# A change to a kernel

A Trainium2 kernel in Tile for eight cores. Each change is traced through the code before it is run; then its result is given, and at the end why.

## The inputs

From the reference program:

~~~python
D_MODEL = 1024
BATCH = 1
SEQ = 1024
DEPTH = 1
HEAD_DIM = 64
NSA_HEADS = 8
NSA_GROUPS = 2
NSA_REP = NSA_HEADS // NSA_GROUPS
CMP_BLOCK = 32
CMP_STRIDE = 16
CMP_HIDDEN = 256
SEL_BLOCK = 64
SEL_TOPK = 16
NSA_WINDOW = 512
NSA_QBLOCK = 128
SWA_HEADS = 8
SWA_KV_HEADS = 2
SWA_REP = SWA_HEADS // SWA_KV_HEADS
SWA_WINDOW = 128
SWA_QBLOCK = 128
D_FF = 4 * D_MODEL
NUM_BUCKETS = 32
MAX_DISTANCE = 1024
N_BIAS_HEADS = NSA_HEADS + SWA_HEADS
RMS_EPS = 1e-6
NSA_Q_DIM = NSA_HEADS * HEAD_DIM
NSA_KV_DIM = NSA_GROUPS * HEAD_DIM
SWA_Q_DIM = SWA_HEADS * HEAD_DIM
SWA_KV_DIM = SWA_KV_HEADS * HEAD_DIM
IN_SIZES = (NSA_Q_DIM,) + (NSA_KV_DIM,) * 6 + (3 * NSA_HEADS, SWA_Q_DIM, SWA_KV_DIM, SWA_KV_DIM, D_MODEL, D_MODEL)
IN_DIM = int(sum(IN_SIZES))
IN_OFFSETS = tuple(int(o) for o in np.cumsum(IN_SIZES)[:-1])
kernel_name = 'hybrid_nsa_swa_sink_gated_block'
_drawn_inputs = setup_float32
def setup_float32(seed: int = 0) -> dict:
    key = jax.random.key(0)
    ks = jax.random.split(key, 20)
    nrm = lambda k, shape, scale: jax.random.normal(k, shape, jnp.float32) * scale
    gain = lambda k: 1.0 + nrm(k, (DEPTH, D_MODEL), 0.05)
    cin = CMP_BLOCK * HEAD_DIM
    return {
        'x': nrm(ks[0], (BATCH, SEQ, D_MODEL), 1.0),
        'norm_mix_pre': gain(ks[1]),
        'norm_mix_post': gain(ks[2]),
        'norm_mlp_pre': gain(ks[3]),
        'norm_mlp_post': gain(ks[4]),
        'w_in': nrm(ks[5], (DEPTH, D_MODEL, IN_DIM), D_MODEL ** -0.5),
        'cmp_pos_k': nrm(ks[6], (DEPTH, CMP_BLOCK, HEAD_DIM), 0.5),
        'cmp_w1_k': nrm(ks[7], (DEPTH, cin, CMP_HIDDEN), cin ** -0.5),
        'cmp_w2_k': nrm(ks[8], (DEPTH, CMP_HIDDEN, HEAD_DIM), CMP_HIDDEN ** -0.5),
        'cmp_pos_v': nrm(ks[9], (DEPTH, CMP_BLOCK, HEAD_DIM), 0.5),
        'cmp_w1_v': nrm(ks[10], (DEPTH, cin, CMP_HIDDEN), cin ** -0.5),
        'cmp_w2_v': nrm(ks[11], (DEPTH, CMP_HIDDEN, HEAD_DIM), CMP_HIDDEN ** -0.5),
        'attn_sinks': nrm(ks[12], (DEPTH, SWA_HEADS), 0.5),
        'rel_bias': nrm(ks[13], (NUM_BUCKETS, N_BIAS_HEADS), 0.5),
        'w_up_nsa': nrm(ks[14], (DEPTH, NSA_Q_DIM, D_MODEL), NSA_Q_DIM ** -0.5),
        'w_up_swa': nrm(ks[15], (DEPTH, SWA_Q_DIM, D_MODEL), SWA_Q_DIM ** -0.5),
        'w_out': nrm(ks[16], (DEPTH, D_MODEL, D_MODEL), D_MODEL ** -0.5),
        'w_mlp_in': nrm(ks[17], (DEPTH, D_MODEL, D_FF), D_MODEL ** -0.5),
        'w_mlp_out': nrm(ks[18], (DEPTH, D_FF, D_MODEL), D_FF ** -0.5),
    }
def setup_float32(seed=0):
    import zlib
    import numpy as np
    out = dict(_drawn_inputs(seed))
    spreads = {}
    factors = {'attn_sinks': 8.0}
    for name, (base, spread) in spreads.items():
        noise = np.random.default_rng([zlib.crc32(name.encode()), seed]).standard_normal(out[name].shape)
        drawn = base * np.exp(spread * noise) if base else spread * noise
        out[name] = jnp.asarray(drawn.astype(out[name].dtype))
    for name, factor in factors.items():
        out[name] = (out[name] * factor).astype(out[name].dtype)
    return out
def setup_inputs():
    return {k: jnp.asarray(v).astype(jnp.bfloat16) for k, v in setup_float32(0).items()}
~~~

## The kernel

This version passes the check below. Parts that the changes do not touch are left out, as marked.

~~~python
import ml_dtypes
import numpy as np
from contextlib import ExitStack
import concourse.bass as bass
from concourse import mybir
from concourse.libnrt import (
    TRN2_NUM_CORES_PER_NODE,
    PhysicalAddress,
    get_dma_mask_from_physical,
    logical_to_physical_core_id,
)
BF = mybir.dt.bfloat16
F32 = mybir.dt.float32
ACT = mybir.ActivationFunctionType
ALU = mybir.AluOpType
AX = mybir.AxisListType
GROUPS = [list(range(8))]
EPS = 1e-6
MASKED = -1e30
DEN_MIN, DEN_MAX, BIAS_MAX = 1e-12, 1e20, 40.0
ALL_IN_RANGE = 128 * 32 + 32 * 16
GUARD_ENGINES = (mybir.EngineType.PE, mybir.EngineType.Activation, mybir.EngineType.DVE)
BRANCHES = ("win", "swa", "cmp", "slc")
OFF_Q, OFF_KV, OFF_GN, OFF_QS, OFF_GA, OFF_GB = 0, 512, 1280, 1304, 2072, 3096
BUCKET_STARTS = list(range(16)) + [16, 21, 27, 35, 46, 59, 77, 99, 128, 166, 216, 280, 363, 470, 609, 790]
def input_shard_spec():
    return {
        "x": (None, ("core_a", "core_b", "hbm"), None),
        "w_up_nsa": (None, None, "hbm"),
        "w_up_swa": (None, None, "hbm"),
        "w_out": (None, "hbm", None),
        "w_mlp_in": (None, None, "hbm"),
        "w_mlp_out": (None, "hbm", None),
    }
def bucket(d):
    return int(np.searchsorted(np.asarray(BUCKET_STARTS), d, side="right") - 1)
# ... lines 37 to 53 left out
def cmp_mask():
    n = np.arange(64)[:, None]
    i = np.arange(514)[None, :]
    return ((i >= 8 * n + 16) & (n < 63)).astype(ml_dtypes.bfloat16)
def bcast(ap, n):
    return ap.unsqueeze(len(ap.shape)).to_broadcast(list(ap.shape) + [n])
def core_of_rank(arm, rank):
    logical = arm.logical - arm.logical % 8 + rank
    return logical_to_physical_core_id(logical % TRN2_NUM_CORES_PER_NODE, arm.node_id_4 & 1, trn_type="TRN2")
def kernel(tc, ins, outs):
# ... lines 64 to 78 left out
    with es:
# ... lines 80 to 85 left out
        dp = es.enter_context(tc.tile_pool(name="dp", bufs=1, space=bass.MemoryType.DRAM))
        e1 = ExitStack()
        bank = [e1.enter_context(tc.tile_pool(name="pbank", bufs=8, space=bass.MemoryType.PSUM))]
        def bank_tile(shape, dtype, name):
            return bank[0].tile(shape, dtype, name=name, tag="bank")
        def after(d, e):
            tc.add_manual_dep(d.ins, e.ins.name, mybir.DependencyInfo(mybir.DependencyClass.Sync, mybir.DependencyReason.DATA),
                              reason="keep the DMA queues short")
        class Exchange:
            def __init__(self, outs, sems):
                self.outs = [o[:] for o in outs]
                self.cm = tc.collective(replica_groups=GROUPS, shared_outs=self.outs, sems=sems)
                self.cc = self.cm.__enter__()
                self.free = list(self.cc.sems)
            def close(self):
                self.cm.__exit__(None, None, None)
            def gather(self, dst, src):
                sem = self.free.pop(0)
                inc = self.cc.remote_dma_broadcast_einops(dst, src, remote_sem=sem, repeat="R p f -> S p R f")
                self.cc.wait_inc(sem, inc, acquire=[dst])
            def scatter(self, dst, src):
                sem = self.free.pop(0)
                inc = self.cc.remote_dma_broadcast_einops(dst, src, remote_sem=sem, rearrange="R p S f -> S p R f")
                self.cc.wait_inc(sem, inc, acquire=[dst])
            def tell_entered(self, token):
                sem = self.free.pop(0)
                told = self.cc.remote_sem_update_broadcast(sem).ins
                self.told = (sem, told.remote_sem_inc(), token)
            def wait_entered(self):
                sem, inc, token = self.told
                self.cc.wait_inc(sem, inc, acquire=[token[:]])
            def swap_with_partner(self, dst, src):
                sem = self.free.pop(0)
                engines = set()
                for arm in tc.SwitchCoreId([mybir.EngineType.Pool], n=128):
                    me, peer = arm.pa.phys, core_of_rank(arm, arm.logical % 8 ^ 1)
                    mask = get_dma_mask_from_physical(me, peer)
                    to = PhysicalAddress.from_phys(peer)
                    self.cc.remote_dma(dst, src, remote_sem=sem, pid=to.pnc, routing_id=to.rid, dma_engine_mask=mask)
                    engines.add(bin(mask).count("1"))
                assert len(engines) == 1, engines
                self.cc.wait_inc(sem, engines.pop(), acquire=[dst])
            def send_to_rank0(self, dsts, srcs):
                def mask(arm, rank):
                    return get_dma_mask_from_physical(core_of_rank(arm, rank), core_of_rank(arm, 0))
# ... lines 131 to 141 left out
        up_ = cp.tile([128, 8, 128], BF, name="up_")
        kvA = al.tile([128, 8, 520], BF, name="kvA")
        kvB = al.tile([128, 8, 520], BF, name="kvB")
        qr = al.tile([128, 8, 128], BF, name="qr")
        hr = al.tile([128, 8, 70], F32, name="hr")
        hT = al.tile([128, 8, 64], BF, name="hT")
        orT = cp.tile([128, 8, 256], BF, name="orT")
        first = Exchange([up_, kvA, kvB, qr, hr, hT, orT], 7)
        xt = cp.tile([128, 1024], BF, name="xt")
# ... lines 151 to 153 left out
        ident = cp.tile([128, 128], BF, name="ident")
        g_.dma_start(out=ident[:], in_=c_ident[:, :])
        gpre = al.tile([8, 128], BF, name="gpre")
        gpre2 = al.tile([8, 128], BF, name="gpre2")
        sy.dma_start(out=gpre[:], in_=ins["norm_mix_pre"][0].rearrange("(k p) -> k p", p=128))
        oh = al.tile([33, 2, 896], BF, name="oh")
        sy.dma_start(out=oh[:], in_=c_oh[bass.ds(half, 1)].rearrange("o b h c -> b (o h) c"))
        tab = al.tile([33, 16], BF, name="tab")
        v.memset(tab[32:33], MASKED)
        g_.dma_start(out=tab[0:32], in_=ins["rel_bias"][:, :])
        wA, wB = (al.tile([128, 8, 256], BF, name=nm) for nm in ("wA", "wB"))
        wQ = al.tile([128, 8, 512], BF, name="wQ")
# ... lines 166 to 169 left out
        wgn = al.tile([128, 8, 24], BF, name="wgn")
        later.append(sy.dma_start(out=wgn[:], in_=w_in_k[:, :, OFF_GN:OFF_GN + 24]))
        w1 = al.tile([128, 2, 2, 2, 256], BF, name="w1")
        pos = al.tile([32, 2, 2, 64], BF, name="pos")
        w2 = al.tile([128, 2, 2, 64], BF, name="w2")
        misc = al.tile([128, 644], BF, name="misc")
        flip, mask = misc[:, 0:128], misc[0:64, 128:642]
        later.append(sy.dma_start(out=misc[:], in_=c_misc[:, :]))
        def w1_dmas():
            for ty, nm in enumerate(("k", "v")):
                w1d = ins["cmp_w1_" + nm][0].rearrange("(m o d) h -> d m o h", m=4, d=64)
                for g in range(2):
                    sy.dma_start(out=w1[64 * g:64 * g + 64, ty].rearrange("d a i h -> d (a i) h").unsqueeze(2), in_=w1d[:, :, bass.ds(pid, 1), :])
        sinks = al.tile([128, 8], BF, name="sinks")
        lkv = [al.tile([128, 520], BF, name=f"lkv{i}") for i in range(2)]
        for loc in lkv:
            g_.memset(loc[:, 256:520], 1.0)
        hb = al.tile([128, 8, 70], F32, name="hb")
        g_.memset(hb[:, :, 63], 0.0)
        vc = al.tile([64, 132], BF, name="vc")
        g_.memset(vc[:], 1.0)
        qz = [[al.tile([128, 4, 2, 64], BF, name=f"q{i}{g}") for g in range(2)] for i in range(2)]
# ... lines 192 to 194 left out
        epst = cp.tile([128, 2], F32, name="epst")
        v.memset(epst[:, 0:1], EPS)
        v.memset(epst[:, 1:2], 4 * EPS)
        warm = cp.tile([128, 1], F32, name="warm")
        s.activation(warm[:], epst[:, 0:1], ACT.Sqrt)
        def rstd_of(ssq, scale, name, e=0):
            r = cp.tile([128, 1], F32, name=name)
            s.activation(r[:], ssq[:], ACT.Sqrt, bias=epst[:, e:e + 1], scale=scale)
            ri = cp.tile([128, 1], F32, name=name + "i")
            v.reciprocal(ri[:], r[:])
            return ri
        def square_sum(src, name):
            sq = cp.tile([128, 2], F32, name=name + "2")
            s.activation(junk[:, 0:512], src[:, 0:512], ACT.Square, accum_out=sq[:, 0:1])
            v.scalar_tensor_tensor(junk[:, 512:1024], src[:, 512:1024], 1.0, src[:, 512:1024], op0=ALU.mult, op1=ALU.mult, accum_out=sq[:, 1:2])
            sm = cp.tile([128, 1], F32, name=name)
            v.tensor_tensor(sm[:], sq[:, 0:1], sq[:, 1:2], op=ALU.add)
            return sm
        def scaled_rows(dst, src, r):
            v.tensor_scalar(dst[:, 0:640], src[:, 0:640], r[:], None, op0=ALU.mult)
            s.activation(dst[:, 640:1024], src[:, 640:1024], ACT.Copy, scale=r[:])
        def transposed_scaled(src, gcol, dst):
            tps = []
            for lo, hi in ((0, 5), (5, 8)):
                tp = bank_tile([128, 5, 128], BF, "tp")
                for k in range(lo, hi):
                    t.transpose(tp[:, k - lo, :], src[:, k * 128:(k + 1) * 128], ident[:])
                tps.append(tp)
            d = v.tensor_tensor(dst[:, 0:5], tps[0][:], bcast(gT[:, gcol:gcol + 5], 128), op=ALU.mult)
            for k in range(5, 8):
                s.activation(dst[:, k], tps[1][:, k - 5], ACT.Copy, scale=gT[:, gcol + k:gcol + k + 1])
            return d
        zero = cp.tile([128, 512], BF, name="zero")
        v.memset(zero[:], 0.0)
        def keep_warm(n):
            for _ in range(n):
                ps = bank_tile([128, 512], F32, "idle")
                t.matmul(ps[:], zero[:, 0:128], zero[:], start=True, stop=True)
        keep_warm(11)
        junk = cp.tile([128, 1024], BF, name="junk")
        rs0 = rstd_of(square_sum(xt, "ss"), 1.0 / 1024, "rs0")
        gT = cp.tile([128, 16], F32, name="gT")
        etm = al.tile([33, 4], BF, name="etm")
# ... lines 238 to 247 left out
        un = cp.tile([128, 1024], BF, name="un")
        scaled_rows(un, xt, rs0)
        v.tensor_copy(out=gT[:, 0:8], in_=gp_ps[:, 0:8])
        uo = cp.tile([128, 8, 128], BF, name="uo")
# ... lines 252 to 261 left out
        fsb = al.tile([2, 2, 896], BF, name="fsb")
# ... lines 263 to 266 left out
        fd = dp.tile([2, 2, 896], BF, name="fd")
        sy.dma_start(out=fd[:], in_=fsb[:])
        fda = fd[:]
        hank = al.tile([128, 2, 832], BF, name="hank")
# ... lines 271 to 274 left out
        sel = al.tile([128, 2, 8], BF, name="sel")
# ... lines 276 to 278 left out
        def kv_banks():
            return [bank_tile([128, 2, 128], F32, "kvp") for _ in range(2)]
        def kv_matmuls(ps, w, q):
            for k in range(8):
                t.matmul(ps[0][:, q], w[:, k, 0:128], uu[q][:, k, :], start=(k == 0 and q == 0), stop=(k == 7), skip_group_check=True)
            for k in range(8):
                t.matmul(ps[1][:, q], uu[q][:, k, :], w[:, k, 128:256], start=(k == 0 and q == 0), stop=(k == 7), skip_group_check=True)
        def kv_out(ps, i, every):
            loc = lkv[i]
            s.activation(loc[:, 0:256].rearrange("p (t c) -> p t c", t=2), ps[0][:], ACT.Copy)
            d = v.tensor_copy(out=loc[:, 256:520].rearrange("p (t c) -> p t c", t=2)[:, :, 2:130], in_=ps[1][:])
            first.gather(every[:], loc[:])
            return d
        def q_matmuls(q):
            for k4 in range(2):
                for r in range(4):
                    wr = wQ[:].rearrange("p k (g r d) -> p k g r d", g=2, r=4)[:, :, :, r, :]
                    for k in range(4 * k4, 4 * k4 + 4):
                        for g in range(2):
                            t.matmul(qp[r % 2][64 * g:64 * g + 64, r // 2, q, :], wr[:, k, g], uu[q][:, k, :],
                                     start=(k == 0 and q == 0 and r < 2), stop=(k == 7), skip_group_check=True)
# ... lines 300 to 302 left out
        def positions():
            for ty in range(2):
                v.tensor_copy(out=pos[:, ty, 1], in_=pos[:, ty, 0])
                t.transpose(pos_ps[:, ty], pos[:, ty].rearrange("o g d -> o (g d)"), ident[0:32, 0:32])
            posT = al.tile([128, 2, 32], F32, name="posT")
            v.tensor_copy(out=posT[:], in_=pos_ps[:])
            posc = al.tile([128, 2, 2, 2], F32, name="posc")
            v.tensor_copy(out=posc[:].rearrange("p y a i -> p y (a i)").unsqueeze(3), in_=posT[:].rearrange("p y (m o) -> p y m o", m=4)[:, :, :, bass.ds(pid, 1)])
            return posc
# ... lines 312 to 315 left out
        qsrc = al.tile([128, 4, 2, 2, 64], BF, name="qsrc")
# ... lines 317 to 329 left out
        def key_tile(hi, kt):
            return 2 * (kt // 2) + hi, (kt % 2) ^ hi
        def k_of(kvx, hi, kt):
            r, q = key_tile(hi, kt)
            return kvx[:, r, 128 * q:128 * q + 128]
        def v_of(kvx, hi, kt, g):
            r, q = key_tile(hi, kt)
            o = 256 + 132 * q + 1 + 65 * g
            return kvx[:, r, o:o + 65]
# ... lines 339 to 345 left out
        ebs = al.tile([128, 2, 512], BF, name="ebs")
        ebn = al.tile([128, 2, 320], BF, name="ebn")
        ebw = al.tile([128, 2, 128], BF, name="ebw")
# ... lines 349 to 356 left out
        gnt = al.tile([24, 2, 2, 64], BF, name="gnt")
# ... lines 358 to 365 left out
        floor = al.tile([128, 4, 2, 4], F32, name="floor")
        g_.memset(floor[:], DEN_MIN)
        g_.tensor_scalar(floor[:, 2, :, 0], misc[:, 642:644][:, bass.ds(half, 1)].to_broadcast([128, 2]), -DEN_MIN, DEN_MIN, op0=ALU.mult, op1=ALU.add)
        ones = al.tile([128, 1], BF, name="ones")
        g_.memset(ones[:], 1.0)
        tok = al.tile([32, 16], BF, name="tok")
        tok2 = al.tile([32, 16], BF, name="tok2")
        tcnt = al.tile([32, 1], F32, name="tcnt")
        tcntb = al.tile([32, 1], BF, name="tcntb")
# ... lines 375 to 377 left out
        dens = al.tile([128, 4, 2, 4], F32, name="dens")
        esink = al.tile([128, 8], F32, name="esink")
# ... lines 380 to 392 left out
        xc = al.tile([128, 2, 2, 64], BF, name="xc")
        xp = al.tile([128, 2, 2, 2, 64], BF, name="xp")
        def compress_inputs():
# ... lines 396 to 400 left out
            vsel = psm.tile([128, 8, 2, 8], F32, name="vsel", tag="sm")
# ... lines 402 to 408 left out
        def hidden_partials():
            hp = [psm.tile([128, 2, 2, 64], F32, name="hp", tag="sm") for g in range(2)]
# ... lines 411 to 422 left out
        def hidden_gelu():
            h4 = al.tile([128, 4, 64], F32, name="h4")
            g_.tensor_tensor(h4[:], hr[:, 0:4, 0:64], hr[:, 4:8, 0:64], op=ALU.add)
            h2 = al.tile([128, 2, 64], F32, name="h2")
            g_.tensor_tensor(h2[:], h4[:, 0:2], h4[:, 2:4], op=ALU.add)
            hx = al.tile([128, 64], F32, name="hx")
            g_.tensor_tensor(hx[:], h2[:, 0], h2[:, 1], op=ALU.add)
            hq = al.tile([128, 64], F32, name="hq")
            g_.tensor_tensor(hq[:], hx[:], hx[:], op=ALU.mult)
            g_.tensor_scalar(hq[:], hq[:], 0.044715, 1.0, op0=ALU.mult, op1=ALU.add)
            g_.tensor_tensor(hq[:], hq[:], hx[:], op=ALU.mult)
            return hx, hq
        def hidden_out(hx, hq):
            ht_ = al.tile([128, 64], F32, name="ht_")
            s.activation(ht_[:], hq[:], ACT.Tanh, scale=0.7978845608028654)
            g_.tensor_scalar(ht_[:], ht_[:], 0.5, 0.5, op0=ALU.mult, op1=ALU.add)
            hg = al.tile([128, 64], BF, name="hg")
            g_.tensor_tensor(hg[:], ht_[:], hx[:], op=ALU.mult)
            first.gather(hT[:], hg[:])
        kcT = al.tile([128, 64], BF, name="kcT")
        def compressed_kv():
            kvc = pmm.tile([128, 2, 512], F32, name="kvc", tag="mm")
            for g in range(2):
                for ht in range(2):
                    t.matmul(kvc[64 * g:64 * g + 64, 0, 0:64], w2[:, 0, ht, :], hT[:, 4 * ht + g, :], start=(ht == 0), stop=(ht == 1), skip_group_check=True)
            for g in range(2):
                for ht in range(2):
                    t.matmul(kvc[0:64, 1, 64 * g:64 * g + 64], hT[:, 4 * ht + 2 + g, :], w2[:, 1, ht, :], start=(ht == 0 and g == 0), stop=(ht == 1), skip_group_check=True)
            v.tensor_copy(out=kcT[:], in_=kvc[:, 0, 0:64])
            v.tensor_copy(out=vc[:, 2:130], in_=kvc[0:64, 1, 0:128])
        bulk = []
        def load(dst, src, dep=None):
            d = sy.dma_start(out=dst, in_=src)
            for e in ([bulk[-2]] if len(bulk) >= 2 else []) + ([dep] if dep is not None else []):
                after(d, e)
            bulk.append(d)
        wG = [wp.tile([128, 8, 512], BF, name=f"wG{i}") for i in range(2)]
# ... lines 460 to 463 left out
        for ab, nm in ((1, "w_up_swa"), (0, "w_up_nsa")):
            wt = wp.tile([128, 4, 512], BF, name=nm)
# ... lines 466 to 469 left out
        wout = wp.tile([128, 4, 1024], BF, name="wout")
# ... lines 471 to 474 left out
        for nm in ("norm_mix_post", "norm_mlp_post"):
            gb = wp.tile([128, 1024], BF, name="gB" + nm)
# ... lines 477 to 481 left out
        for i in range(4):
            wt = wp.tile([128, 8, 512], BF, name=f"wm1_{i}")
# ... lines 484 to 488 left out
        pmm = e2.enter_context(tc.tile_pool(name="pmm", bufs=2, space=bass.MemoryType.PSUM, reuse_waits="tile"))
        pac = e2.enter_context(tc.tile_pool(name="pac", bufs=1, space=bass.MemoryType.PSUM, reuse_waits="tile"))
        psm = e2.enter_context(tc.tile_pool(name="psm", bufs=2, space=bass.MemoryType.PSUM, reuse_waits="tile"))
        gsel = al.tile([128, 3, 2, 4], F32, name="gsel")
        esel = al.tile([128, 2], F32, name="esel")
        def gate_values():
            for b in range(3):
                v.tensor_scalar(gsel[:, b], hr[:, :, 64:70].rearrange("p (k i) (g b) -> p g k i b", i=2, b=3)[:, :, :, 0, b], 0.5, 0.5, op0=ALU.mult, op1=ALU.add)
            v.tensor_copy(out=esel[:].unsqueeze(2), in_=esink[:].rearrange("p (g r) -> p g r", g=2)[:, :, bass.ds(rep, 1)])
        class Branch:
            def __init__(self, nm, gate, sink=False):
                self.nm, self.gate, self.sink = nm, gate, sink
                self.acc = None
                self.o = al.tile([128, 4, 2, 64], BF, name="o" + nm)
                self.den = dens[:, BRANCHES.index(nm)]
            def sums(self, sink_term=None):
                base = self.acc[:]
                dn = bass.AP(tensor=base.tensor, offset=base.offset, ap=[base.ap[0], [577, 2], [66, 4]])
                if self.sink:
                    v.tensor_tensor(self.den, dn, bcast(esel[:], 4) if sink_term is None else sink_term, op=ALU.add)
                else:
                    v.tensor_scalar(self.den, dn, 1e-30, None, op0=ALU.max)
            def normalize(self, cf=None):
                a4 = self.acc[:, :, 0:264].rearrange("p g (q c) -> p g q c", c=66)[:, :, :, 1:65]
                if cf is None:
                    cf = ap_.tile([128, 2, 4], F32, name="cf")[:]
                    v.reciprocal(cf, self.den)
                    if self.gate is not None:
                        v.tensor_tensor(cf, cf, gsel[:, self.gate], op=ALU.mult)
                v.tensor_tensor(self.o[:].rearrange("p q g d -> p g q d"), a4, bcast(cf, 64), op=ALU.mult)
            def finish(self):
                self.sums()
                self.normalize()
        class Step:
            rows = 128
            def __init__(self, br, kvx, hi, q, eb, bias, width, kts):
                self.br, self.kvx, self.hi, self.q, self.eb, self.bias = br, kvx, hi, q, eb, bias
                self.parts, off = [], 0
                for kt in kts:
                    j0, j1 = 64 * kt, min(512, 64 * kt + width)
                    self.parts.append((kt, j0, j1, off))
                    off += j1 - j0
                self.n = off
                self.first = kts[0] == 0
                self.last = kts[-1] == 7
            def scores(self):
                self.st = pmm.tile([128, 2, 512], F32, name="st", tag="mm")
                for kt, j0, j1, off in self.parts:
                    for g in range(2):
                        t.matmul(self.st[:, g, off:off + j1 - j0], k_of(self.kvx, self.hi, kt), self.q[g][:, j0:j1], start=True, stop=True)
            def full_scores(self, less=None):
                self.st = pmm.tile([128, 2, 512], F32, name="st", tag="mm")
                for kt, j0, j1, off in self.parts:
                    for g in range(2):
                        dst = self.st[:, g, off:off + j1 - j0]
                        t.matmul(dst, k_of(self.kvx, self.hi, kt), self.q[g][:, j0:j1], start=True, stop=True, skip_group_check=True)
                        for lo, hi, col in self.bias:
                            if lo < j1 - j0:
                                n = min(hi, j1 - j0) - lo
                                t.matmul(dst[:, lo:lo + n], flip, hank[:, g, col:col + n], start=False, stop=True, skip_group_check=True)
                        if less is not None:
                            for qt in range(j0 // 128, 4):
                                a, b = max(j0, 128 * qt), min(j1, 128 * qt + 128)
                                if a < b:
                                    t.matmul(dst[:, a - j0:b - j0], less[:, g, qt], ident[:, a - 128 * qt:b - 128 * qt], start=False, stop=True, skip_group_check=True)
            def max_into(self, mx):
                for kt, j0, j1, off in self.parts:
                    w = mx[:, :, j0:j1]
                    v.tensor_tensor(w, w, self.st[:, :, off:off + j1 - j0], op=ALU.max)
            def full_exp(self):
                self.pt = ap_.tile([128, 2, 512], BF, name="pt")
                s.activation(self.pt[:, :, 0:self.n], self.st[:, :, 0:self.n], ACT.Exp, scale=0.125)
            def exp(self):
                n = self.n
                self.pt = ap_.tile([128, 2, 512], BF, name="pt")
                s.activation(self.pt[:, :, 0:n], self.st[:, :, 0:n], ACT.Exp, scale=0.125)
                for kt, j0, j1, off in self.parts:
                    w = self.pt[:, :, off:off + j1 - j0]
                    v.tensor_tensor(w, w, self.eb[:, :, 0:j1 - j0], op=ALU.mult)
            def products(self):
                if self.first:
                    self.br.acc = pac.tile([128, 2, 512], F32, name="acc", tag="acc")
                for kt, j0, j1, off in self.parts:
                    for g in range(2):
                        for qt in range(4):
                            a, b = max(j0, 128 * qt), min(j1, 128 * qt + 128)
                            if a >= b:
                                continue
                            t.matmul(self.br.acc[a - 128 * qt:b - 128 * qt, g, 66 * qt + g:66 * qt + g + 65], self.pt[:, g, off + a - j0:off + b - j0],
                                     v_of(self.kvx, self.hi, kt, g), start=(kt == 0 and qt == 0), stop=(kt == 7),
                                     skip_group_check=True)
        pc = al.tile([64, 2, 512], BF, name="pc")
        class CmpStep:
            last = True
            rows = 64
            def __init__(self, br, q):
                self.br, self.q = br, q
            def scores(self):
                self.st = pmm.tile([64, 2, 512], F32, name="stc", tag="mm")
                for g in range(2):
                    t.matmul(self.st[:, g, :], kcT[:], self.q[g], start=True, stop=True)
            def full_scores(self, less=None):
                self.st = pmm.tile([64, 2, 512], F32, name="stc", tag="mm")
                for g in range(2):
                    t.matmul(self.st[:, g, :], kcT[:], self.q[g], start=True, stop=True, skip_group_check=True)
                    t.matmul(self.st[:, g, :], ident[0:64, 0:64], away[:], start=False, stop=True, skip_group_check=True)
                    if less is not None:
                        for qt in range(4):
                            t.matmul(self.st[:, g, 128 * qt:128 * qt + 128], less[:, g, qt, 0:64], ident[:], start=False, stop=True, skip_group_check=True)
            def max_into(self, mx):
                v.tensor_tensor(mx[0:64], mx[0:64], self.st[:], op=ALU.max)
            def full_exp(self):
                self.pt = pc
                s.activation(self.pt[:], self.st[:], ACT.Exp, scale=0.125)
            def exp(self):
                self.pt = pc
                for g in range(2):
                    s.activation(self.pt[:, g], self.st[:, g], ACT.Exp, scale=0.125)
                    v.tensor_tensor(self.pt[:, g, :], self.pt[:, g, :], mask[:, bass.ds(half, 512)], op=ALU.mult)
            def products(self):
                self.br.acc = pmm.tile([128, 2, 512], F32, name="accc", tag="mm")
                for g in range(2):
                    for qt in range(4):
                        t.matmul(self.br.acc[:, g, 66 * qt + g:66 * qt + g + 65], self.pt[:, g, 128 * qt:128 * qt + 128], vc[:, 1 + 65 * g:66 + 65 * g],
                                 start=(qt == 0), stop=True, skip_group_check=True)
        def evacuate(ps, w, k4, engine_copy):
            engine_copy(out=oS[:, k4, 0, w].rearrange("p k q j -> p k (q j)"), in_=ps)
        def for_odd_cores(w):
            for q in range(2):
                v.tensor_copy(out=oS[:, :, 1, w, q, :], in_=oS[:, :, 0, w, 1 - q, :])
        def transposed(dst, qts, os_, first_, last):
            for i, o in enumerate(os_):
                for n, qt in enumerate(qts):
                    t.matmul(dst[:, n, :], o[:, qt].rearrange("p g d -> p (g d)"), ident[:], start=(first_ and i == 0 and n == 0),
                             stop=(last and i == len(os_) - 1), skip_group_check=True)
        def swa_out():
            ps = pmm.tile([128, 4, 128], F32, name="ops", tag="mm")
            transposed(ps, range(4), [swa.o], True, True)
            evacuate(ps[:], 0, slice(0, 4), v.tensor_copy)
            for_odd_cores(0)
        def nsa_banks():
            return pmm.tile([128, 2, 128], F32, name="opsa", tag="mm"), pac.tile([128, 2, 128], F32, name="opsb", tag="acc")
        def nsa_transposed(ps, os_, first_, last):
            for h in range(2):
                transposed(ps[h], (2 * h, 2 * h + 1), os_, first_, last)
        def nsa_out(ps):
            evacuate(ps[0][:], 1, slice(0, 2), v.tensor_copy)
            evacuate(ps[1][:], 1, slice(2, 4), s.copy)
            for_odd_cores(1)
        def guarded_softmax(br, steps):
            rows = steps[0].rows
            mx = wA[:, 0:4].rearrange("p (g a) c -> p g (a c)", g=2)
            v.memset(mx, 8 * MASKED)
            for st in steps:
                st.full_scores()
                st.max_into(mx)
            row = ap_.tile([128, 2, 4], F32, name="row")
            for g in range(2):
                tp = psm.tile([128, 4, 128], BF, name="tpx", tag="sm")
                for qt in range(4):
                    t.transpose(tp[:, qt, 0:rows], mx[0:rows, g, 128 * qt:128 * qt + 128], ident[0:rows, 0:rows])
                v.tensor_reduce(row[:, g], tp[:, :, 0:rows], axis=AX.X, op=ALU.max)
            if br.sink:
                for g in range(2):
                    v.tensor_scalar(row[:, g], row[:, g], sink8[:, g:g + 1], None, op0=ALU.max)
            some = ap_.tile([128, 2, 4], F32, name="some")
            v.tensor_scalar(some[:], row[:], MASKED, None, op0=ALU.is_gt)
            neg = ap_.tile([128, 2, 4], BF, name="neg")
            v.scalar_tensor_tensor(neg[:], row[:], -1.0, some[:], op0=ALU.mult, op1=ALU.mult)
            less = wA[:, 4:8].rearrange("p a (b c) -> p (a b) c", b=2).rearrange("p (g q) c -> p g q c", g=2)
            v.tensor_copy(out=less, in_=bcast(neg[:], 128))
            for st in steps:
                st.full_scores(less)
                st.full_exp()
                st.products()
            term = None
            if br.sink:
                sk = ap_.tile([128, 2, 4], F32, name="sk")
                v.tensor_tensor(sk[:], neg[:], bcast(sink8[:], 4), op=ALU.add)
                s.activation(sk[:], sk[:], ACT.Exp, scale=0.125)
                term = sk[:]
            br.sums(term)
            br.normalize()
        win, swa, slc, cmpr = Branch("win", 2), Branch("swa", None, True), Branch("slc", 1), Branch("cmp", 0)
        steps = [Step(win, kvA, 1, qT[0], ebn, ((0, 256, 0), (256, 320, 576)), 320, kts) for kts in ((0,), (1,), (2,), (3, 5), (4, 6, 7))]
        steps += [Step(swa, kvB, 1, qT[1], ebw, ((0, 128, 704),), 128, kts) for kts in ((0, 1, 2, 3), (4, 5, 6, 7))]
        steps += [Step(slc, kvB, 0, qT[0], ebs, ((0, 512, 0),), 512, kts) for kts in ((0,), (1,), (2,), (3, 5), (4, 6, 7))]
        steps += [CmpStep(cmpr, qT[0])]
        gts = [cp.tile([128, 4, 256], BF, name=f"gt{ab}") for ab in range(2)]
        def gate_work():
            for ab in (1, 0):
                for c2 in range(2):
                    gp = psm.tile([128, 2, 256], F32, name="gp", tag="sm")
                    for ct in range(2):
                        for q in range(2):
                            for k in range(8):
                                c = 2 * c2 + ct
                                t.matmul(gp[:, ct, 128 * q:128 * q + 128], wG[ab][:, k, 128 * c:128 * c + 128], uu[q][:, k, :],
                                         start=(k == 0 and q == 0 and ct == 0), stop=(k == 7), skip_group_check=True)
                                if k % 4 == 3:
                                    if (ct, q, k) == (1, 1, 7):
                                        s.activation(gts[ab][:, 2 * c2:2 * c2 + 2], gp[:], ACT.Tanh, scale=0.5)
                                    yield
        filler = gate_work()
        def fill(n):
            for _ in range(n):
                next(filler, None)
        oS = al.tile([128, 4, 2, 2, 2, 64], BF, name="oS")
        hcell = []
        hooks = {
            0: compress_inputs,
            1: hidden_partials,
            4: lambda: (hcell.extend(hidden_gelu()), gate_values()),
            7: lambda: hidden_out(*hcell),
            10: compressed_kv,
        }
        steps[0].scores()
        for i, st in enumerate(steps):
            if i + 1 < len(steps):
                steps[i + 1].scores()
            st.exp()
            if i in hooks:
                hooks[i]()
            if i:
                steps[i - 1].products()
                if steps[i - 1].last and steps[i - 1].br is not slc:
                    steps[i - 1].br.finish()
            if i == 10:
                with tc.block():
                    tc.mark_branch_hint_location("guard", hint="LikelyTaken", engines=(mybir.EngineType.PE,))
                    fill(1)
            elif i >= 5 and st is not steps[-1]:
                fill(3)
            if i == 8:
                swa_out()
        steps[-1].products()
        slc.sums()
        cmpr.sums()
        rc = ap_.tile([128, 2, 2, 4], F32, name="rc")
        v.reciprocal(rc[:], dens[:, 2:4])
        fine = al.tile([128, 32], F32, name="fine")
        cnt = al.tile([128, 1], F32, name="cnt")
        cntb = al.tile([128, 1], BF, name="cntb")
        d32 = dens[:].rearrange("p b g q -> p (b g q)")
        v.tensor_tensor(fine[:], d32, floor[:].rearrange("p b g q -> p (b g q)"), op=ALU.is_ge)
        v.tensor_tensor(rc[:], rc[:], gsel[:, 0:2], op=ALU.mult)
        v.scalar_tensor_tensor(fine[:], d32, DEN_MAX, fine[:], op0=ALU.is_le, op1=ALU.mult, accum_out=cnt[:])
        slc.normalize(rc[:, 1])
        v.tensor_copy(out=cntb[:], in_=cnt[:])
        cmpr.normalize(rc[:, 0])
        fill(9)
        total = psm.tile([1, 1], F32, name="total", tag="sm")
        t.matmul(total[:], cntb[:], ones[:], start=True, stop=False)
        t.matmul(total[:], tcntb[:], ones[0:32], start=False, stop=True)
        count = al.tile([1, 1], mybir.dt.int32, name="count")
        v.tensor_copy(out=count[:], in_=total[:])
        ops = nsa_banks()
        nsa_transposed(ops, [win.o, slc.o], True, False)
        fill(99)
        nsa_transposed(ops, [cmpr.o], False, True)
        nsa_out(ops)
        in_range = nc.values_load(count[0:1, 0:1], engines=GUARD_ENGINES)
        with tc.If(in_range < ALL_IN_RANGE, preferred_fallthrough_block=True, label="guard"):
            v.tensor_scalar(hank[:], hank[:], 8.0, None, op0=ALU.mult)
            away = al.tile([64, 512], BF, name="away")
            v.tensor_scalar(away[:], mask[:, bass.ds(half, 512)], 1.0, -8 * MASKED, op0=ALU.subtract, op1=ALU.mult)
            sink8 = al.tile([128, 2], F32, name="sink8")
            v.tensor_scalar(sink8[:].unsqueeze(2), sinks[:].rearrange("p (g r) -> p g r", g=2)[:, :, bass.ds(rep, 1)], 8.0, None, op0=ALU.mult)
            for br in (win, swa, slc, cmpr):
                guarded_softmax(br, [st for st in steps if st.br is br])
            swa_out()
            ops = nsa_banks()
            nsa_transposed(ops, [win.o, slc.o, cmpr.o], True, True)
            nsa_out(ops)
        first.scatter(orT[:], oS[:].rearrange("p k z w q j -> p (k z) (w q j)"))
        s.activation(warm[:], gts[0][:, 3, 255:256], ACT.Sqrt, scale=0.0)
        first.close()
        e2.close()
        bank[0] = es.enter_context(tc.tile_pool(name="pbank2", bufs=8, space=bass.MemoryType.PSUM, reuse_waits="tile"))
        second_in = {nm: cp.tile(sh, BF, name=nm) for nm, sh in (("zrcv", [128, 2, 512]), ("u2_1", [128, 8, 128]), ("frcv", [128, 2, 512]))}
        entered = [cp.tile([128, 1], BF, name=f"entered{i}") for i in range(2)]
        for e in entered:
            v.memset(e[:], 0.0)
        ea.close()
        bp = es.enter_context(tc.sbuf_pool(name="bp", bufs=2, reuse_waits="tile"))
        m2p = es.enter_context(tc.sbuf_pool(name="m2p", bufs=1, reuse_waits="tile"))
        wm2 = [m2p.tile([128, 4, 1024], BF, name=f"wm2_{i}") for i in range(4)]
        def load_wm2(pieces, dep):
            for n in pieces:
                i, k = n // 2, n % 2
                load(wm2[i][:, 2 * k:2 * k + 2], w2v[:, 4 * i + 2 * k:4 * i + 2 * k + 2, :], dep=dep)
        fin = [m2p.tile([128, 8, 256], BF, name=f"fin{c}") for c in range(4)]
        second = Exchange(list(second_in.values()) + [entered[0]], 4)
        second.tell_entered(entered[0])
        ysw = cp.tile([128, 4, 256], BF, name="ysw")
        yT = cp.tile([128, 4, 256], BF, name="yT")
        for ab in (1, 0):
            orx = orT[:, :, 128 * (1 - ab):128 * (1 - ab) + 128]
            y1 = (yT, ysw)[ab]
            for c2 in range(2):
                up = bank_tile([128, 2, 256], F32, "up")
                for ct in range(2):
                    c = 2 * c2 + ct
                    for r in range(4):
                        rhs = orx[:, 2 * r:2 * r + 2, :].rearrange("p h (q j) -> p q h j", q=2)
                        t.matmul(up[:, ct, :].rearrange("p (q h j) -> p q h j", q=2, h=2), wup[ab][:, r, 128 * c:128 * c + 128], rhs,
                                 start=(r == 0 and ct == 0), stop=(r == 3), skip_group_check=True)
                c4 = slice(2 * c2, 2 * c2 + 2)
                up_i = v.scalar_tensor_tensor(y1[:, c4], gts[ab][:, c4], 1.0, up[:], op0=ALU.add, op1=ALU.mult)
                if (ab, c2) == (1, 0):
                    load_wm2((0, 1), up_i)
                if ab == 0:
                    v.tensor_tensor(yT[:, c4], yT[:, c4], ysw[:, c4], op=ALU.add)
        def pair_sum(matmuls, nm):
            part = [bank_tile([128, 512], F32, nm + "p") for _ in range(2)]
            snd = cp.tile([128, 2, 512], BF, name=nm + "snd")
            matmuls(part, 1, True)
            v.tensor_copy(out=snd[:, 0], in_=part[0][:])
            s.activation(snd[:, 1], part[1][:], ACT.Copy)
            rcv = second_in[nm + "rcv"]
            second.swap_with_partner(rcv[:], snd[:])
            own = [bank_tile([128, 512], F32, nm + "o") for _ in range(2)]
            matmuls(own, 0, False)
            for n in range(2):
                t.matmul(own[n][:], ident[:], rcv[:, n], start=False, stop=True)
            return own
        rz_i = None
        def normed(ps, nm):
            sq = cp.tile([128, 2], F32, name=nm + "sq")
            for n in range(2):
                s.activation(junk[:, 512 * n:512 * n + 512], ps[n][:], ACT.Square, accum_out=sq[:, n:n + 1])
            sm = cp.tile([128, 1], F32, name=nm + "sm")
            nonlocal rz_i
            rz_i = v.tensor_tensor(sm[:], sq[:, 0:1], sq[:, 1:2], op=ALU.add)
            return sm
        def z_part(ps, q, last):
            for n, k in ((n, k) for n in range(2) for k in range(4)):
                t.matmul(ps[n][:], yT[:, k, 128 * q:128 * q + 128], wout[:, k, 512 * n:512 * n + 512], start=(k == 0), stop=(last and k == 3))
        z = pair_sum(z_part, "z")
        rz = rstd_of(normed(z, "nz"), 1.0 / 1024, "rz", 1)
        keep_warm(13)
        load_wm2(range(2, 8), rz_i)
        h1 = cp.tile([128, 1024], BF, name="h1")
        zn = cp.tile([128, 1024], BF, name="zn")
        lo, hi = slice(0, 512), slice(512, 1024)
        s.activation(zn[:, lo], z[0][:], ACT.Copy, scale=rz[:])
        v.scalar_tensor_tensor(zn[:, hi], z[1][:], rz[:], gB[0][:, hi], op0=ALU.mult, op1=ALU.mult)
        v.tensor_tensor(zn[:, lo], zn[:, lo], gB[0][:, lo], op=ALU.mult)
        v.tensor_tensor(h1[:, lo], zn[:, lo], xt[:, lo], op=ALU.add)
        v.tensor_tensor(h1[:, hi], zn[:, hi], xt[:, hi], op=ALU.add)
        rs2 = rstd_of(square_sum(h1, "ss2"), 1.0 / 1024, "rs2")
        scaled_rows(un, h1, rs2)
        u2 = [cp.tile([128, 8, 128], BF, name="u2_0"), second_in["u2_1"]]
        transposed_scaled(un, 8, u2[0])
        second.swap_with_partner(u2[1][:], u2[0][:])
        for a in fin:
            g_.memset(a[:], 0.0)
        hid = m2p.tile([128, 16, 2, 128], BF, name="hid")
        for q, i in [(0, 0), (0, 1), (1, 0), (1, 1), (0, 2), (1, 2), (0, 3), (1, 3)]:
            ps = bank_tile([128, 4, 128], F32, "m1")
            for c in range(4):
                for k in range(8):
                    t.matmul(ps[:, c, :], wm1[i][:, k, 128 * c:128 * c + 128], u2[q][:, k, :], start=(k == 0), stop=(k == 7))
            rl = bp.tile([128, 4, 128], BF, name="rl")
            s.activation(rl[:], ps[:], ACT.Relu)
            v.tensor_tensor(hid[:, 4 * i:4 * i + 4, q], rl[:], rl[:], op=ALU.mult)
        def f_part(ps, q, last):
            for n, k in ((n, k) for n in range(2) for k in range(16)):
                t.matmul(ps[n][:], hid[:, k, q, :], wm2[k // 4][:, k % 4, 512 * n:512 * n + 512], start=(k == 0), stop=(last and k == 15))
        f = pair_sum(f_part, "f")
        second.wait_entered()
        second.close()
        third = Exchange(fin + [entered[1]], 5)
        third.tell_entered(entered[1])
        rf = rstd_of(normed(f, "nf"), 1.0 / 1024, "rf")
        ho = cp.tile([128, 1024], BF, name="ho")
        fn = cp.tile([128, 1024], BF, name="fn")
        for c in (0, 2, 1, 3):
            cs = slice(256 * c, 256 * c + 256)
            src = f[c // 2][:, 256 * (c % 2):256 * (c % 2) + 256]
            if c >= 2:
                s.activation(fn[:, cs], src, ACT.Copy, scale=rf[:])
                v.tensor_tensor(fn[:, cs], fn[:, cs], gB[1][:, cs], op=ALU.mult)
            else:
                v.scalar_tensor_tensor(fn[:, cs], src, rf[:], gB[1][:, cs], op0=ALU.mult, op1=ALU.mult)
            v.tensor_tensor(ho[:, cs], h1[:, cs], fn[:, cs], op=ALU.add)
        third.send_to_rank0([fin[c] for c in (0, 2, 1, 3)], [ho[:, 256 * c:256 * c + 256] for c in (0, 2, 1, 3)])
        third.wait_entered()
        third.close()
        ov = out.rearrange("(r j h) d -> h j r d", r=8, h=2)
        for c in (0, 2, 1, 3):
            for h in range(2):
                sy.dma_start(out=ov[h, :, :, 256 * c:256 * c + 256], in_=fin[c][64 * h:64 * h + 64])
~~~

## The check

Each version is built for the chip and then run in the instruction-level simulator with its race detector on. The run must end, and the outputs must be finite and agree with the reference within bounds. A version can fail by a data race, a semaphore race, a deadlock, NaN or inf, wrong values, a read of memory that it has not written, or a refusal by the build. The simulator fills memory that was never written with NaN and refuses most reads of bytes that still belong to an earlier tile. Tile gives a tile its slot at its first write; tiles of one tag take their slots in the order in which the code first writes them, while other ready work may be reordered; a deadlock over slots is found when the kernel is built.

## Change 1, to the kernel above

~~~diff
--- before.py
+++ after.py
@@ -736,7 +736,7 @@
         slc.normalize(rc[:, 1])
         v.tensor_copy(out=cntb[:], in_=cnt[:])
         cmpr.normalize(rc[:, 0])
-        fill(9)
+        fill(6)
         total = psm.tile([1, 1], F32, name="total", tag="sm")
         t.matmul(total[:], cntb[:], ones[:], start=True, stop=False)
         t.matmul(total[:], tcntb[:], ones[0:32], start=False, stop=True)
@@ -744,11 +744,12 @@
         v.tensor_copy(out=count[:], in_=total[:])
         ops = nsa_banks()
         nsa_transposed(ops, [win.o, slc.o], True, False)
-        fill(99)
         nsa_transposed(ops, [cmpr.o], False, True)
         nsa_out(ops)
         in_range = nc.values_load(count[0:1, 0:1], engines=GUARD_ENGINES)
-        with tc.If(in_range < ALL_IN_RANGE, preferred_fallthrough_block=True, label="guard"):
+        with tc.If(in_range == ALL_IN_RANGE, preferred_fallthrough_block=False, label="guard") as safe:
+            pass
+        with safe.Else():
             v.tensor_scalar(hank[:], hank[:], 8.0, None, op0=ALU.mult)
             away = al.tile([64, 512], BF, name="away")
             v.tensor_scalar(away[:], mask[:, bass.ds(half, 512)], 1.0, -8 * MASKED, op0=ALU.subtract, op1=ALU.mult)
@@ -760,6 +761,7 @@
             ops = nsa_banks()
             nsa_transposed(ops, [win.o, slc.o, cmpr.o], True, True)
             nsa_out(ops)
+        fill(99)
         first.scatter(orT[:], oS[:].rearrange("p k z w q j -> p (k z) (w q j)"))
         s.activation(warm[:], gts[0][:, 3, 255:256], ACT.Sqrt, scale=0.0)
         first.close()
~~~

### Trace

1. The diff, hunk by hunk.
- `fill(9)` becomes `fill(6)`: three fewer advances of `gate_work` before `total`. It touches tag "sm" of `psm` (2 slots), `wG`, `uu` and `gts`.
- `fill(99)` between the two `nsa_transposed` calls is removed; this touches PE order around `ops`.
- The guard becomes `If(in_range == ALL_IN_RANGE, preferred_fallthrough_block=False)` with an empty body, and the old body moves to `safe.Else()`.
- `fill(99)` is inserted after the Else, before `first.scatter`.

2. Trips of the generator. Each (ab, c2) has 2 ct x 2 q x 2 yields = 8, so the four `gp` tiles give 32. `steps` holds 5+2+5+1 = 13 entries. Trips i = 5, 6, 7, 8, 9, 11 give 18, and i = 10 gives 1, so 19 are done at loop exit. The old `fill(9)` reached 28 and the new `fill(6)` reaches 25. Yield 24 comes after the third tile's Tanh, so yield 25 is the first four matmuls (ct=0, q=0, k=0..3) of the fourth `gp` (ab=0, c2=1). The last `fill(99)` runs yields 26 to 32 and the Tanh into `gts[0][:, 2:4]`.

3. Does `total` find a slot? The fourth `gp` holds one "sm" slot from its first write. The third `gp` is finished by its Tanh at yield 24, so the other slot can go to `total`. The read `v.tensor_copy(out=count[:], in_=total[:])` then frees it. No wait here points to later gate work.

4. Does the guard deadlock on "sm"? `guarded_softmax` makes two `tpx` tiles per branch, eight in all, while the fourth `gp` now stays live across the block. A scheme that handed out slots strictly in turn would give the first `tpx` the `gp` slot, whose release lies after the block, and that would be a cycle. However, slots are taken from a free pool at first write, so the first `tpx` takes the slot `total` left. The second `tpx` waits for `v.tensor_reduce(row[:, g], tp[:, :, 0:rows], ...)` of the first, which depends only on its own transposes. The same holds through the eighth. One slot suffices; what remains is a modest risk about how that allocation is treated at the block's edge.

5. Is the half-built `gp` sum damaged? `gp` is 2 x 256 x 4 = 2048 bytes, exactly one bank. The Trainium skill's PSUM page says a `first_mm` clears bits only in the output's own bank and quadrants. The guard's starts are in `mm`, `acc` and the other "sm" slot. The later q=1 and ct=1 matmuls use start=False and find their columns' bits still clear, because the start came at yield 25 and no other matmul enters that bank. They overwrite first and add afterwards.

6. Do the `ops` matmuls change without the fill? The first call has `first_` True, and the `cmpr.o` call adds with start False into banks from `nsa_banks()`. The removed fill wrote other banks only, and `cmpr.normalize` writes the operand that Tile orders. Nothing depended on the gap.

7. Is `==` the same test as `not <`? `fine` has 32 values per partition, giving at most 128 x 32 = 4096. The token count adds 32 x 16 = 512, as `ALL_IN_RANGE` writes it. Per-row counts of 32 and 16 are exact in bf16 and their sum of 4608 in fp32. The count cannot exceed the limit through the first term; `tcnt`'s writer is left out, but `tok2` has 16 columns in 32 rows, so the token count is likely at most 512. The paths therefore match. The Else form directly follows its If, as required; acceptance of an empty body is not settled by the printed lines.

8. Who uses what the Else writes? The body runs on PE, ACT and DVE, the engines in `GUARD_ENGINES`. It rewrites `hank`, `wA`, the branch outputs and `oS`, none of which the late fill reads. That fill reads `wG` and `uu`, which the guard leaves alone.

9. Does anything read `gts` too early? The only reader between is `s.activation(warm[:], gts[0][:, 3, 255:256], ...)`, which comes after the new `fill(99)`. The `up` evacuation and `e2.close()` follow too. The `psm` tile is read by its Tanh before the pool closes.

10. Weighing. No race or lost value was found. The riskiest point is the fourth `gp` living across the conditional; the free slot left after `count` is copied closes it. The empty If body is a smaller build risk. The forecast is a pass, with deadlock as the main alternative.

Verdict before the run: it passes the check (chance of passing: 74 in 100).

### Result

The version deadlocked.

~~~text
concourse.bass_interp.DeadlockException: Deadlock detected!
Tile tpx_1285 (needed by I-1224, BassTileConditionalBlock from kernel.py::750) is waiting for a slot of tag 'sm' of pool 'psm' (bufs=2); only 1 of that tag's slots is held (by gp_1191), but this control-flow block can't start until as many are free as its body uses.
If the tiles on a line above must be live at the same time, raise bufs= for their tag or give some of them another tag.
Core 0, ins I-1864, InstMatmult from kernel.py::686 deadlocked waiting for instruction I-1224, BassTileConditionalBlock from kernel.py::750 to start in instruction I-1864
Core 0, ins I-1865, InstMatmult from kernel.py::686 deadlocked waiting for instruction I-1864, InstMatmult from kernel.py::686 to start in instruction I-1865
Core 0, ins I-1866, InstMatmult from kernel.py::686 deadlocked waiting for instruction I-1865, InstMatmult from kernel.py::686 to start in instruction I-1866
Core 0, ins I-1871, InstMatmult from kernel.py::686 deadlocked waiting for instruction I-1870, InstMatmult from /op
~~~

## Trying a fix

The message says block I-1224 cannot start: its body uses both "sm" slots, and gp_1191 holds one. Its end is cut off. The loop makes 6 x 3 + 1 = 19 advances of `gate_work`, and `fill(6)` makes 25. Each `gp` takes 8, so advance 25 starts the fourth, whose Tanh, at advance 32, now follows the Else. Its matmuls wait for the block and the block for its slot: a cycle. Step 4 wrongly let the `tpx` tiles share one slot. Moving `fill(99)` set this off, together with a count that is no multiple of 8. While the body uses both "sm" slots, a repair must leave no `gp` open at the block. `fill(5)` stops at 24 and keeps the late fill; closing the fourth before it would undo that. The "mm" and "acc" tiles before the guard have all their readers before it.

~~~diff
--- before.py
+++ after.py
@@ -737,5 +737,5 @@
         v.tensor_copy(out=cntb[:], in_=cnt[:])
         cmpr.normalize(rc[:, 0])
-        fill(6)
+        fill(5)
         total = psm.tile([1, 1], F32, name="total", tag="sm")
         t.matmul(total[:], cntb[:], ones[:], start=True, stop=False)
~~~

Advance 24 includes the third `gp` tile's Tanh, and `total` is read by the copy into `count`, so both "sm" slots can be free for the block. The fourth `gp` is then first written after the `tpx` tiles, and its eight advances and Tanh precede the read of `gts` and the pool's close. The remaining risk is a second fault behind the deadlock, in the empty If body or the changed branch form. That weighs little. Chance of passing: 88 in 100.

The patched version passed the check.

The run confirms that stopping at advance 24 removes the deadlock, and that the empty If body and the changed branch form pass here; the patched version was not run on a chip. The patch cures the fault. It gives up one advance, four matmuls, of gate work before the guard, so that eight instead of seven follow it. Raising `bufs` would not fit: the printed tiles of `pmm`, `pac` and `psm` take 4 + 2 + 2 banks, all eight.

## Why change 1 failed

The rule that decides the case is in the message: a control-flow block "can't start until as many are free as its body uses". The demand for a tag is checked as a whole before the block, not only tile by tile inside it.

Before the change, `fill(99)` stood ahead of the guard and ran the generator to its end. Every `gp` had then been read by its Tanh, so none held a slot of `psm` when the block was due.

On a chip. The build stops while the instructions are being ordered, so no program exists and nothing reaches a chip.

The trace in hindsight. Step 4 had the right tags, and step 2 the right count of 25. Step 4 asked about the fourth `gp` across the guard, then closed the question with "One slot suffices". It assumed that taking slots one at a time from the free pool is enough, as in straight-line code, and left out what the block needs free at its start.

The printed code shows the conflict. `guarded_softmax` writes `tp = psm.tile([128, 4, 128], BF, name="tpx", tag="sm")` once per g, against `bufs=2`, while the Tanh that releases `gp` is issued only by the `fill(99)` after the block. Step 4 called the treatment at the block's edge "a modest risk" and did not follow it up. Step 10 repeated the false closure with "the free slot left after `count` is copied closes it". Step 5 leaned on the same assumption where it placed the guard's starts in "the other "sm" slot": the block asks for both slots.

Step 7's open question about the empty If body was not the fault: the patched version keeps that body and passes.

To carry over. When work is moved past a conditional block, count the slots of each tag still held by tiles that its body does not use and whose last access is kept after the block, and require all the slots of that tag that its body uses to be free of them at its start. That number is not the number of tiles: here the body writes eight `tpx` tiles and needs two slots. For a generator, find which advance creates each tile and which issues its final read.
